# A change to a kernel

A Trainium2 kernel in Tile. Each change is traced through the code before it is run; then its result is given, and at the end why.

## The inputs

From the reference program:

~~~python
D_MODEL = 1024
BATCH = 1
SEQ = 1024
DEPTH = 2
CHUNK = 64
Q_BLOCK = 128
N_A_LAYERS = DEPTH // 2
N_B_LAYERS = DEPTH - N_A_LAYERS
HEAD_DIM = 64
FOX_HEADS = D_MODEL // HEAD_DIM
DIFF_HEADS = D_MODEL // (2 * HEAD_DIM)
DIFF_V_DIM = 2 * HEAD_DIM
D_FF = 2816
CONV_WIDTH = 3
ROPE_THETA = 10000.0
LN_EPS = 1e-5
RMS_EPS = 1e-5
DN_ALPHA = (2 * DEPTH) ** 0.25
DN_BETA = (8 * DEPTH) ** -0.25
kernel_name = 'yoco_fox_diffattn_convffn_deepnorm'
_drawn_inputs = setup_inputs
def setup_inputs(seed: int = 0) -> dict:
    key = jax.random.key(seed)
    ks = jax.random.split(key, 20)
    d = D_MODEL
    f32 = jnp.float32
    nrm = lambda k, shape, sc: jax.random.normal(k, shape, f32) * sc
    return {
        'x': jax.random.normal(ks[0], (BATCH, SEQ, d), f32),
        'a_w_in': nrm(ks[1], (N_A_LAYERS, d, 3 * d + FOX_HEADS), d ** -0.5),
        'a_b_f': jax.random.uniform(ks[2], (N_A_LAYERS, FOX_HEADS), f32, 1.0, 6.0),
        'a_w_out': nrm(ks[3], (N_A_LAYERS, d, d), DN_BETA * d ** -0.5),
        'kv_w': nrm(ks[4], (d, 2 * DIFF_HEADS * HEAD_DIM + DIFF_HEADS * DIFF_V_DIM), d ** -0.5),
        'b_w_q': nrm(ks[5], (N_B_LAYERS, d, 2 * DIFF_HEADS * HEAD_DIM), d ** -0.5),
        'b_lambda': nrm(ks[6], (N_B_LAYERS, 4, HEAD_DIM), 0.1),
        'b_subln_g': 1.0 + nrm(ks[7], (N_B_LAYERS, DIFF_V_DIM), 0.02),
        'b_w_out': nrm(ks[8], (N_B_LAYERS, DIFF_HEADS * DIFF_V_DIM, d), DN_BETA * d ** -0.5),
        'ffn_w_in': nrm(ks[9], (DEPTH, d, 2 * D_FF), d ** -0.5),
        'ffn_conv_w': nrm(ks[10], (DEPTH, CONV_WIDTH, 2 * D_FF), CONV_WIDTH ** -0.5),
        'ffn_conv_b': nrm(ks[11], (DEPTH, 2 * D_FF), 0.02),
        'ffn_w_out': nrm(ks[12], (DEPTH, D_FF, d), DN_BETA * D_FF ** -0.5),
        'ln_attn_g': 1.0 + nrm(ks[13], (DEPTH, d), 0.02),
        'ln_attn_b': nrm(ks[14], (DEPTH, d), 0.02),
        'ln_ffn_g': 1.0 + nrm(ks[15], (DEPTH, d), 0.02),
        'ln_ffn_b': nrm(ks[16], (DEPTH, d), 0.02),
    }
def setup_inputs(seed=0):
    import zlib
    import numpy as np
    out = dict(_drawn_inputs(seed))
    spreads = {}
    factors = {'b_subln_g': 8.0, 'ffn_conv_b': 5.87}
    for name, (base, spread) in spreads.items():
        noise = np.random.default_rng([zlib.crc32(name.encode()), seed]).standard_normal(out[name].shape)
        drawn = base * np.exp(spread * noise) if base else spread * noise
        out[name] = __import__('jax').numpy.asarray(drawn.astype(out[name].dtype))
    for name, factor in factors.items():
        out[name] = (out[name] * factor).astype(out[name].dtype)
    return out
~~~

## The kernel

This version passes the check below. Parts that the changes do not touch are left out, as marked.

~~~python
import math
from contextlib import ExitStack
import numpy as np
import concourse.bass as bass
from concourse import mybir
from concourse.masks import make_identity
from concourse._compat import with_exitstack
F32 = mybir.dt.float32
F32R = mybir.dt.float32r
AF = mybir.ActivationFunctionType
ALU = mybir.AluOpType
AX = mybir.AxisListType
PSUM = bass.MemoryType.PSUM
DRAM = bass.MemoryType.DRAM
P = 128
S = 1024
D = 1024
KT = D // P
NT = S // P
HD = 64
NHA = 16
NHB = 8
FF = 2816
NH = FF // P
# ... lines 25 to 28 left out
class Weave:
    def __init__(self):
        self.clock = 0.0
        self.at = {}
    def run(self, *streams):
        live = [dict(gen=g, total=t, ahead=a, done=0.0, cond=None) for g, t, a in streams]
        while live:
            best, when = None, None
            for st in live:
                r = st["cond"]() if st["cond"] else 0.0
                if r is None:
                    continue
                r = max(r, self.clock)
                key = (r, st["done"] / st["total"] - st["ahead"])
                if best is None or key < when:
                    best, when = st, key
            self.clock = when[0]
            best["cond"] = None
            c = next(best["gen"], None)
            if c is None:
                live.remove(best)
            elif callable(c):
                best["cond"] = c
            else:
                self.clock += c
                best["done"] += c
    def after(self, key, lat=0.0):
        return lambda: None if key not in self.at else self.at[key] + lat
def plain(gen):
    for _ in gen:
        pass
# ... lines 60 to 66 left out
def trunk_kernel(ctx, tc, A):
# ... lines 68 to 71 left out
    def pools(*names, side=None):
        st = ExitStack()
        kw = {"side": side} if side else {}
        return st, [st.enter_context(tc.tile_pool(name=n, bufs=1, reuse_waits="tile", **kw)) for n in names]
    const = ctx.enter_context(tc.tile_pool(name="const", bufs=1))
    wpool = ctx.enter_context(tc.tile_pool(name="wpool", bufs=3))
    sm = ctx.enter_context(tc.tile_pool(name="sm", bufs=6))
    psum = ctx.enter_context(tc.tile_pool(name="psum", bufs=2, space=PSUM))
    dram = ctx.enter_context(tc.tile_pool(name="dram", bufs=1, space=DRAM))
    ident = const.tile([P, P], F32, name="ident")
    make_identity(nc, ident)
    ident_r = const.tile([P, P], F32R, name="ident_r")
    nc.vector.tensor_copy(ident_r, ident)
    mask_f = const.tile([P, P], F32, name="mask_f")
    mask_a = const.tile([P, P], F32R, name="mask_a")
# ... lines 87 to 90 left out
    mask_b = const.tile([P, 64], F32R, name="mask_b")
# ... lines 92 to 94 left out
    mhalf = const.tile([P, 1], F32, name="mhalf")
    nc.gpsimd.memset(mhalf, -0.5)
    qk_scale = const.tile([P, 1], F32, name="qk_scale")
    nc.vector.memset(qk_scale[0:HD], -0.125)
    nc.vector.memset(qk_scale[HD:P], 1.0)
    xh = [None, None]
    xl = [None, None]
    def new_x(pool):
        for s in range(2):
            xh[s] = pool.tile([P, KT, 512], F32R, name=f"xh{s}", tag=f"xh{s}")
            xl[s] = pool.tile([P, KT, 512], F32R, name=f"xl{s}", tag=f"xl{s}")
    def xcols(parts, k, t0, n):
        s, o = divmod(t0, 512)
        return parts[s][:, k, o:o + n]
    def round_to(eng, out, in_):
        if eng == "act":
            nc.scalar.copy(out, in_)
        elif eng == "dve":
# ... lines 113 to 118 left out
    def split_w(src, eng, n=1024, into=None):
        raw = wpool.tile([P, n], F32, name="raw", tag="raw", bufs=2)
        nc.sync.dma_start(out=raw, in_=src)
        if into is None:
            into = (wpool.tile([P, n], F32R, name="whi", tag="whi"), wpool.tile([P, n], F32R, name="wlo", tag="wlo"))
        round_to(eng[0], into[0], raw)
        sub(eng[1], into[1], raw, f32(into[0]))
        return into
    def mm3_steps(ps, pairs, every, cost):
        n = 3 * len(pairs)
        i = 0
        for lh, ll, rh, rl in pairs:
            for a, b in ((lh, rh), (lh, rl), (ll, rh)):
                nc.tensor.matmul(ps, a, b, start=(i == 0), stop=(i == n - 1))
                i += 1
                if i % every == 0:
                    yield every * cost
    def mm3(ps, pairs):
        plain(mm3_steps(ps, pairs, 3, 0.0))
    def x_half(w, s):
        return [(w[0][:, k * P:(k + 1) * P], w[1][:, k * P:(k + 1) * P], xh[s][:, k, :], xl[s][:, k, :])
                for k in range(KT)]
    def layer_norm(y, g_bc, b_bc):
        st = sm.tile([P, 2, 6], F32, name="st", tag="st", bufs=3)
        for h in range(2):
            nc.vector.bn_stats(st[:, h, :], y[:, h * 512:(h + 1) * 512])
        mv = sm.tile([P, 2], F32, name="mv", tag="mv", bufs=3)
        nc.vector.bn_aggr(mv, st.rearrange("p a b -> p (a b)"))
        rs = sm.tile([P, 1], F32, name="rs", tag="rs", bufs=3)
        nc.gpsimd.tensor_scalar(rs, mv[:, 1:2], 1.0, EPS, ALU.mult, ALU.add)
        nc.gpsimd.tensor_tensor(rs, rs, mhalf, ALU.pow)
        nm = sm.tile([P, 1], F32, name="nm", tag="nm", bufs=3)
        nc.gpsimd.tensor_scalar(nm, mv[:, 0:1], rs, -1.0, ALU.mult, ALU.mult)
        nc.scalar.activation(y, y, AF.Identity, bias=nm, scale=rs)
        nc.vector.tensor_tensor(y, y, g_bc, ALU.mult)
        nc.vector.tensor_tensor(y, y, b_bc, ALU.add)
    def x_from(y, t):
        s, o = divmod(t * P, 512)
        for g in range(2):
            ps = psum.tile([P, 4, P], F32, name="tps", tag="T")
            for k in range(4):
                nc.tensor.transpose(ps[:, k, :], y[:, (4 * g + k) * P:(4 * g + k + 1) * P], ident)
            hi = xh[s][:, 4 * g:4 * g + 4, o:o + P]
            lo = xl[s][:, 4 * g:4 * g + 4, o:o + P]
            nc.scalar.copy(hi, ps)
# ... lines 164 to 214 stand in the diff
                for s in range(2):
# ... lines 216 to 223 stand in the diff
                        mm3(us[half][:, s * 512:(s + 1) * 512], x_half(ws[half], s))
            ts = []
            for half in range(2):
                c = i + half * NH
                u = us[half]
                t = fp.tile([P, S], F32, name="t", tag="t", bufs=3)
                nc.scalar.activation(t, u, AF.Identity, bias=cb[:, c:c + 1], scale=cw[:, 2, c:c + 1])
                for j in (1, 2):
                    nc.vector.scalar_tensor_tensor(t[:, j:], u[:, :S - j], cw[:, 2 - j, c:c + 1], t[:, j:],
                                                   ALU.mult, ALU.add)
                ts.append(t)
            nc.scalar.activation(ts[0], ts[0], AF.Silu)
            nc.vector.tensor_tensor(ts[0], ts[0], ts[1], ALU.mult)
            hi = fp.tile([P, S], F32R, name="hh", tag="hh", bufs=4)
            lo = fp.tile([P, S], F32R, name="hl", tag="hl", bufs=4)
            round_to("act", hi, ts[0])
            sub("gps", lo, ts[0], f32(hi))
            return hi, lo
        def down(c, hs, first, wide):
            ws = []
            for n, i in enumerate(c):
                into = None if n >= 2 else (fp.tile([P, D], F32R, name="w2hi", tag="w2hi", bufs=2),
                                            fp.tile([P, D], F32R, name="w2lo", tag="w2lo", bufs=2))
                ws.append(split_w(A["w2"][layer, i], ("act", "gps"), into=into))
            for t in range(NT):
                tt = slice(t * P, (t + 1) * P)
                if wide:
                    ps = psum.tile([P, S], F32, name="dn", tag="S")
                for h in range(2):
                    cc = slice(h * 512, (h + 1) * 512)
                    o = ps[:, cc] if wide else psum.tile([P, 512], F32, name="dn", tag="D" if h else "T")
                    mm3(o, [(hs[n][0][:, tt], hs[n][1][:, tt], ws[n][0][:, cc], ws[n][1][:, cc])
                            for n in range(len(c))])
                    if first:
                        nc.vector.scalar_tensor_tensor(Y[t][:, cc], Y[t][:, cc], ALPHA, o, ALU.mult, ALU.add)
                    elif not wide:
                        nc.vector.tensor_tensor(Y[t][:, cc], Y[t][:, cc], o, ALU.add)
                if wide:
                    nc.vector.tensor_tensor(Y[t], Y[t], ps, ALU.add)
                yield t
        chunks = [(2 * i, 2 * i + 1) for i in range(NH // 2 - 2)] + [tuple(range(NH - 4, NH))]
        prev = None
        for n, c in enumerate(chunks):
            hs = [hidden(c[0])]
            if prev:
# ... lines 269 to 274 stand in the diff
            new_x(xp)
# ... lines 276 to 282 stand in the diff
    def fox(xp, pool, top):
        oT_d = dram.tile([KT, P, S], F32, name="oTd")
        q_d = [dram.tile([HD, 2, S], F32R, name=f"qd{h}") for h in range(NHA)]
        k_d = [dram.tile([HD, 2, S], F32R, name=f"kd{h}") for h in range(NHA)]
        v_d = [dram.tile([P, 4, NT, P], F32R, name=f"vd{g}") for g in range(NHA // 4)]
        c_d = dram.tile([NHA, S], F32, name="cd")
        PT = 5
        scratch = lambda shape, nm: pool.tile(shape, F32, name=nm, tag="pt", bufs=PT)
        def load_x(s, k):
            raw = scratch([P, 512], "xraw")
            nc.sync.dma_start(out=raw, in_=A["xT"][:, k, s * 512:(s + 1) * 512])
# ... lines 294 to 301 stand in the diff
            src = A["av0"] if g == 0 else A["av"]
            wv = []
            for c in range(0, KT, per):
                m = min(per, KT - c) * n
                i = c // per if g == 0 else 2 * (g - 1) + c // per
                wv.append(split_w(src[i, :, :m], ("gps", "gps"), m))
                if g == 0 and c == 0:
                    for k in range(3):
                        load_x(0, k)
            if g == 0:
                for s, k in [(0, k) for k in range(3, KT)] + [(1, k) for k in range(KT)]:
                    load_x(s, k)
                bc_row(bf_bc, A["b_f"])
            def prs(t, ks):
                out = []
                for k in ks:
                    w, o = wv[k // per], (k % per) * n
                    out.append((xcols(xh, k, t * P, P), xcols(xl, k, t * P, P), w[0][:, o:o + n], w[1][:, o:o + n]))
                return out
            first = []
            if g == 0:
                first = [psum.tile([P, 512], F32, name="vp", tag="D" if t < 2 else "T") for t in range(4)]
                for k in range(KT):
                    for t in range(4):
                        (lh, ll, rh, rl), = prs(t, [k])
                        for i, (a, b) in enumerate(((lh, rh), (lh, rl), (ll, rh))):
                            nc.tensor.matmul(first[t][:, :n], a, b, start=k == 0 and i == 0, stop=k == KT - 1 and i == 2)
            for t in range(NT):
                if first:
                    ps = first.pop(0)
                    yield 24 * 116
                else:
                    ps = psum.tile([P, 512], F32, name="vp", tag="D")
                    yield from mm3_steps(ps[:, :n], prs(t, range(KT)), 8, 116 if g == 0 else 109)
                if g == 0:
                    nc.vector.tensor_tensor(fz[:, t, :], ps[:, 256:n], bf_bc, ALU.add)
                vt = const.tile([P, 4, 2, HD], F32R, name="vt", tag="vt", bufs=2)
# ... lines 339 to 344 left out
        def gates():
            n = NT * NHA
            z = fz.rearrange("p t h -> p (t h)")
            na, u, e, r, l = (scratch([P, n], f"g{i}") for i in range(5))
            nc.vector.scalar_tensor_tensor(na, z, -1.0, z, ALU.mult, ALU.min)
            nc.scalar.activation(e, na, AF.Exp)
            nc.vector.tensor_scalar(u, e, 1.0, None, ALU.add)
            nc.scalar.activation(l, u, AF.Ln)
            nc.vector.tensor_scalar(na, u, -1.0, None, ALU.add)
            nc.vector.tensor_tensor(e, e, na, ALU.subtract)
            nc.vector.reciprocal(r, u)
            nc.vector.tensor_tensor(e, e, r, ALU.mult)
            nc.vector.tensor_tensor(l, l, e, ALU.add)
            nc.vector.tensor_scalar(z, z, 0.0, None, ALU.min)
            nc.vector.tensor_tensor(z, z, l, ALU.subtract)
            ps = psum.tile([P, S], F32, name="gps", tag="S")
            for t in range(NT):
                nc.tensor.transpose(ps[:NHA, t * P:(t + 1) * P], fz[:, t, :], ident)
            ls = scratch([NHA, S], "ls")
            nc.vector.tensor_copy(ls, ps[:NHA, :])
            one = scratch([NHA, S], "one")
            nc.vector.memset(one, 1.0)
            c = scratch([NHA, S], "c")
            nc.vector.tensor_tensor_scan(out=c, data0=one, data1=ls, initial=0.0, op0=ALU.mult, op1=ALU.add)
            nc.sync.dma_start(out=c_d, in_=c)
        def qk(h):
            w = split_w(A["aqk"][h], ("gps", "gps"))
            hl = top.tile([P, 2, S], F32R, name="hl", tag="hl")
            for s in range(2):
                cs = slice(s * 512, (s + 1) * 512)
                ps = psum.tile([P, 512], F32, name="pj", tag="D")
                yield from mm3_steps(ps, x_half(w, s), 6, 216)
                nc.scalar.mul(hl[:, 0, cs], ps, qk_scale)
                nc.vector.scalar_tensor_tensor(hl[:, 1, cs], ps, qk_scale, f32(hl[:, 0, cs]), ALU.mult, ALU.subtract)
                move(out=q_d[h][:, :, cs], in_=hl[0:HD, :, cs])
                move(out=k_d[h][:, :, cs], in_=hl[HD:P, :, cs])
                end = W.clock
                if s == 1:
# ... lines 383 to 388 stand in the diff
            kb = pool.tile([P, S], F32R, name="kb", tag="kb", bufs=2)
            move(out=q2, in_=q_d[h].rearrange("p l s -> (p l) s"))
            for n, kk in enumerate((ka, kb)):
                move(out=kk, in_=k_d[h][:, n:n + 1, :].broadcast_to([HD, 2, S]))
            vv = pool.tile([P, NT, P], F32R, name="vv", tag="vv", bufs=3)
            move(out=vv, in_=v_d[h // 4][:, h % 4, :, :])
            cbc = pool.tile([P, S], F32, name="cbc", tag="cb", bufs=2)
            bc_row(cbc, c_d[h])
            if h % 2 == 0:
                oTs[h // 2] = pool.tile([P, S], F32, name="oT", tag="oT", bufs=2)
            return q2, ka, kb, cbc, vv, oTs[h // 2]
        def scores(i, q2, ka, kb, cbc):
            w = (i + 1) * P
            ps = psum.tile([P, S], F32, name="sc", tag="S")
            for c0 in range(0, w, 512):
                n = min(512, w - c0)
                dg = c0 + n == w
                nc.tensor.matmul(ps[:, c0:c0 + n], q2[:, i * P:w], ka[:, c0:c0 + n], start=True, stop=False)
                nc.tensor.matmul(ps[:, c0:c0 + n], q2[:, i * P:w], kb[:, c0:c0 + n], start=False, stop=not dg)
                if dg:
                    nc.tensor.matmul(ps[:, w - P:w], ident_r, mask_a, start=False, stop=True)
            pt = scratch([P, S], "pt")
            mn = sm.tile([P, 1], F32, name="mn", tag="mn")
            nc.vector.tensor_tensor_reduce(out=pt[:, :w], in0=ps[:, :w], in1=cbc[:, :w], op0=ALU.add,
                                           op1=ALU.min, scale=1.0, scalar=3e38, accum_out=mn)
            rs = sm.tile([P, 1], F32, name="rsum", tag="rsum")
            nc.scalar.activation(pt[:, :w], pt[:, :w], AF.Exp, bias=mn, scale=-1.0, accum_out=rs)
            rr = sm.tile([P, 1], F32, name="rr", tag="rr")
            nc.vector.reciprocal(rr, rs)
            nc.gpsimd.tensor_scalar(pt[:, :w], pt[:, :w], rr, 1.0, ALU.mult, ALU.mult)
            return pt
        def value(h, j, pts, vv, oT):
            pv = psum.tile([P, 256], F32, name="pv", tag="D")
# ... lines 422 to 442 left out
            for g in range(j + 1):
                if g >= 2:
                    yield lambda: wait[0][2]
                    down(*wait.pop(0)[:2])
# ... lines 447 to 449 left out
                wait.append((g, ts, r))
            while wait:
                yield lambda: wait[0][2]
                down(*wait.pop(0)[:2])
# ... lines 454 to 459 left out
            if h == NHA - 1:
                nc.sync.dma_start(out=oT_d[h // 2, :, c], in_=oT[:, c])
            elif h % 2 == 1 and j == NT // 2 - 1:
                nc.sync.dma_start(out=oT_d[h // 2], in_=oT)
        heads = {}
        def score_stream():
            for h in range(NHA):
                if h == 0:
                    yield W.after(("qk", 0), 7000)
                    heads[0] = load(0)
                q2, ka, kb, cbc, vv, oT = heads[h]
                for i in range(NT):
                    if i == 4 and h + 1 < NHA:
                        yield W.after(("qk", h + 1), 2000)
                        heads[h + 1] = load(h + 1)
                    u = h * 4 + i // 2
                    n = h * NT + i
                    if i % 2 == 0 and u >= 2:
                        yield W.after(("val", u - 2))
                    if n >= 2:
                        yield W.after(("sfree", n - 2))
                    W.at["sm", u, i % 2] = (scores(i, q2, ka, kb, cbc), W.clock)
                    cost = 108 * (i + 1) + 107
                    W.at["sfree", n] = W.clock + cost + 400 + 160 * (i + 1)
                    W.at["smt", u, i % 2] = W.clock + cost + 1500 + 600 * (i + 1)
                    yield cost
        def value_stream():
            for u in range(NHA * 4):
                h, j = divmod(u, 4)
                for q in range(2):
                    yield W.after(("smt", u, q))
                pts = [W.at["sm", u, q][0] for q in range(2)]
                yield from value(h, j, pts, heads[h][4], heads[h][5])
                W.at["val", u] = W.clock
        def dense():
            yield from v_group(0)
            gates()
            yield from qk(0)
            for g in range(4):
                nxt = v_group(g + 1) if g < 3 else iter(())
                for h in range(4 * g + 1, min(4 * g + 5, NHA)):
                    yield from take(nxt, 8)
                    if h == 4 * g + 4:
# ... lines 503 to 523 stand in the diff
            wv[0] = [split_w(A["bv"][2 * p + n], ("gps", "gps") if p > 1 else ("act", "dve")) for n in range(2)]
        for t in tiles:
            ps = psum.tile([P, 256], F32, name="vp", tag="D")
            prs = []
            for k in range(KT):
                w, o = wv[0][k // 4], (k % 4) * 256
                prs.append((xcols(xh, k, t * P, P), xcols(xl, k, t * P, P), w[0][:, o:o + 256], w[1][:, o:o + 256]))
            yield from mm3_steps(ps, prs, 8, 109)
            vt = const.tile([P, 2, 2, P], F32R, name="vt", tag="vt", bufs=2)
            src = ps.rearrange("p (h d) -> p h d", h=2)
            nc.scalar.copy(vt[:, :, 0, :], src)
            nc.vector.tensor_tensor(vt[:, :, 1, :], src, f32(vt[:, :, 0, :]), ALU.subtract)
# ... lines 536 to 547 stand in the diff
        bc_row(lp, A["lam"])
        lr = const.tile([P, 2], F32, name="lr")
        lj = big.tile([P, HD], F32, name="lj", tag="pt", bufs=5)
        for m in range(2):
            nc.vector.tensor_tensor_reduce(out=lj, in0=lp[:, 2 * m * HD:(2 * m + 1) * HD],
                                           in1=lp[:, (2 * m + 1) * HD:(2 * m + 2) * HD], op0=ALU.mult, op1=ALU.add,
                                           scale=1.0, scalar=0.0, accum_out=lr[:, m:m + 1])
        nc.scalar.activation(lr, lr, AF.Exp)
        nlam = const.tile([P, 1], F32, name="nlam")
        nc.vector.tensor_tensor(nlam, lr[:, 1:2], lr[:, 0:1], ALU.subtract)
        nc.vector.tensor_scalar(nlam, nlam, -LAMBDA_INIT, None, ALU.add)
        gsub = const.tile([P, 1], F32, name="gsub")
        nc.sync.dma_start(out=gsub, in_=A["subln"])
        nc.vector.tensor_scalar(gsub, gsub, 1.0 - LAMBDA_INIT, None, ALU.mult)
        def b_qk(h):
# ... lines 563 to 570 stand in the diff
                    ps = psum.tile([P, 512], F32, name="pj", tag="D")
                    yield from mm3_steps(ps, x_half(w, s), 6, 216)
                    nc.scalar.mul(tr[0:HD, cs], ps[HD:P, :], c)
                    nc.scalar.mul(tr[HD:P, cs], ps[0:HD, :], c)
                    nc.vector.scalar_tensor_tensor(t[:, cs], ps, c, cosT[:, cs], ALU.mult, ALU.mult)
                    nc.gpsimd.tensor_tensor(tr[:, cs], tr[:, cs], sinT[:, cs], ALU.mult)
                    nc.vector.tensor_tensor(t[:, cs], t[:, cs], tr[:, cs], ALU.add)
                    nc.scalar.copy(hl[:, 0, cs], t[:, cs])
                    nc.vector.tensor_tensor(hl[:, 1, cs], t[:, cs], f32(hl[:, 0, cs]), ALU.subtract)
                    for b in range(2):
                        move(out=(q_d if is_q else k_d)[h][:, b, :, cs], in_=hl[b * HD:(b + 1) * HD, :, cs])
                    end = W.clock
                    if s == 1 and is_q:
                        W.at["qk", h] = end
                    yield lambda: end + 900
        def load(h):
            kas, kbs = [], []
            for m in range(2):
                ka = big.tile([P, S], F32R, name="ka", tag="ka", bufs=3)
                kb = big.tile([P, S], F32R, name="kb", tag="kb", bufs=3)
                rows = k_d[h][32 * m:32 * m + 32].rearrange("c b l s -> (c b) l s")
                for n, kk in enumerate((ka, kb)):
                    move(out=kk, in_=rows[:, n:n + 1, :].broadcast_to([HD, 2, S]))
                kas.append(ka)
                kbs.append(kb)
            vv = big.tile([P, NT, 2, P], F32R, name="vv", tag="vv", bufs=2)
            move(out=vv.rearrange("p t a d -> p t (a d)"), in_=v1_d[h // 2][:, h % 2, :, :])
            return kas, kbs, vv
        def load_q(h, i):
            q2s = []
            for m in range(2):
                q2 = big.tile([P, 256], F32R, name="q2", tag="q2", bufs=4)
                rows = q_d[h][32 * m:32 * m + 32].rearrange("c b l s -> (c b l) s")
                move(out=q2, in_=rows[:, i * P:i * P + 256])
                q2s.append(q2)
            return q2s
        def scores(i, q, ka, kb):
# ... lines 608 to 618 left out
            pt = big.tile([P, S], F32, name="pt", tag="pt", bufs=5)
# ... lines 620 to 629 left out
        def value(h, i, pt, vv):
            pv = psum.tile([P, 2, P], F32, name="pv", tag="D")
# ... lines 632 to 651 left out
            for g in range(0, nk, 4):
                ts, r = up(g)
                yield 109 * min(4, nk - g)
                wait.append((g, ts, r))
            while wait:
                yield lambda: wait[0][2]
                g, ts, _ = wait.pop(0)
# ... lines 659 to 672 left out
        def out_stream():
            for h in range(NHB):
                for i in range(NT):
                    yield W.after(("o", h, i))
                    tp = psum.tile([P, P], F32, name="otp", tag="T")
                    nc.tensor.transpose(tp, outs.pop((h, i)), ident)
                    ot = pool.tile([P, P], F32, name="ot", tag="ot", bufs=2)
                    nc.scalar.mul(ot, tp, gsub)
                    nc.sync.dma_start(out=oT_d[h, :, i * P:(i + 1) * P], in_=ot)
                    W.at["out", h, i] = W.clock
                    yield 109
        outs, heads = {}, {}
        def score_stream():
            for h in range(NHB):
                if h == 0:
                    yield W.after(("qk", 0), 7000)
# ... lines 689 to 691 left out
                for i in range(NT):
                    if i == 4 and h + 1 < NHB:
                        yield W.after(("qk", h + 1), 2000)
                        heads[h + 1] = load(h + 1)
                    n = h * NT + i
                    if i % 2 == 0 and n + 2 < NHB * NT:
                        heads[(n + 2) // NT, (i + 2) % NT] = load_q((n + 2) // NT, (i + 2) % NT)
                    if n >= 2:
                        yield W.after(("val", n - 2))
                    got = []
                    for m in range(2):
                        if n:
                            yield W.after(("sfree", n - 1, m))
                        q = heads[h, i - i % 2][m][:, (i % 2) * P:(i % 2 + 1) * P]
                        got.append(scores(i, q, kas[m], kbs[m]))
                        cost = 108 * (i + 1) + 60
                        W.at["sfree", n, m] = W.clock + cost + 600 + 300 * (i + 1)
                        yield cost
                    W.at["sm", n] = combine(i, *got)
                    W.at["smt", n] = W.clock + 1500 + 600 * (i + 1)
        def value_stream():
            for h in range(NHB):
                for i in range(NT):
                    n = h * NT + i
                    yield W.after(("smt", n))
                    if n >= 2:
                        yield W.after(("out", (n - 2) // NT, (n - 2) % NT))
                    yield from value(h, i, W.at["sm", n], heads[h][2])
                    W.at["val", n] = W.clock
        def dense():
            clock = lambda: W.clock
            yield from b_v(0, clock, range(6, NT))
            yield from b_qk(0)
            for p in range(NHB // 2):
                nxt = b_v(p + 1, clock) if p < NHB // 2 - 1 else iter(())
                for h in range(2 * p + 1, min(2 * p + 3, NHB)):
                    yield from take(nxt, 16)
                    if h == 2 * p + 2:
# ... lines 730 to 756 stand in the diff
        pend.append((y, t))
        if t:
            x_from(*pend.pop(0))
# ... lines 760 to 779 stand in the diff
        return w.reshape(k // P, P, m // n, n).transpose(2, 1, 0, 3).reshape(m // n, P, (k // P) * n)
    def vcols(w):
        return w.reshape(2, 4, P, -1, 256).transpose(3, 0, 2, 1, 4).reshape(-1, P, 1024)
    def pair(a, b):
        k = a.shape[0]
        return np.stack([a.reshape(k, -1, HD), b.reshape(k, -1, HD)], 2).reshape(k, -1)
    def halves(w):
        k = w.shape[0]
        return w.reshape(k, 2, NHB, 2, HD // 2).transpose(0, 2, 3, 1, 4).reshape(k, -1)
    aw, kv, bq = i["a_w_in"][0], i["kv_w"], i["b_w_q"][0]
    lg, lb, fg, fb = i["ln_attn_g"], i["ln_attn_b"], i["ln_ffn_g"], i["ln_ffn_b"]
    w0 = np.concatenate([aw[:, 2 * D:2 * D + 256], aw[:, 3 * D:]], 1).reshape(KT, P, -1)
    w0 = np.concatenate([w0, np.zeros_like(w0[:1])])
    av0 = w0.reshape(3, 3, P, -1).transpose(0, 2, 1, 3).reshape(3, P, -1)
    inv = (1.0 / (np.float32(10000.0) ** (np.arange(0, HD, 2, dtype=np.float32) / np.float32(HD)))).astype(np.float32)
    ang = np.arange(S, dtype=np.float32)[None, :] * inv[:, None]
    cos, sin = np.cos(ang), np.sin(ang)
    out = {
        "xT": i["x"][0].T.reshape(KT, P, S).transpose(1, 0, 2),
        "x": i["x"][0],
        "aqk": cols(pair(aw[:, 0:D], aw[:, D:2 * D]), P),
        "av0": av0,
        "av": vcols(aw[:, 2 * D + 256:3 * D]),
        "b_f": i["a_b_f"][0],
        "awo": i["a_w_out"][0].reshape(KT, P, D),
        "bk": cols(halves(kv[:, 0:1024]), P),
        "bq": cols(halves(bq), P),
        "bv": vcols(kv[:, 1024:2048]),
        "lam": i["b_lambda"][0].reshape(-1),
        "subln": i["b_subln_g"][0].reshape(P, 1),
        "bwo": i["b_w_out"][0].reshape(KT, P, D),
        "w1": np.stack([cols(i["ffn_w_in"][n], P) for n in range(2)]),
        "w2": i["ffn_w_out"].reshape(2, NH, P, D),
        "cw": i["ffn_conv_w"].reshape(2, 3, 2 * NH, P).transpose(0, 3, 1, 2),
        "cb": i["ffn_conv_b"].reshape(2, 2 * NH, P).transpose(0, 2, 1),
        "lnp": np.stack([lg[0], lb[0], fg[0], fb[0], lg[1], lb[1], fg[1], fb[1]]),
        "cosT": np.concatenate([cos, cos, cos, cos]),
        "sinT": np.concatenate([-sin, -sin, sin, sin]),
    }
    return {k: np.ascontiguousarray(v) for k, v in out.items()}
def kernel(**inputs):
    import concourse.bacc as _bacc
    import concourse.tile as _tile
    from concourse.bass_utils import run_bass_kernel_spmd as _run
# ... lines 824 to 828 left out
    aps["out"] = nc.dram_tensor("out_0_dram", (S, D), F32, kind="ExternalOutput").ap()
# ... lines 830 to 832 left out
    return r.results[0]["out_0_dram"].reshape(1, S, D)
~~~

## The check

Each version is built for the chip and then run in the instruction-level simulator with its race detector on. The run must end, and the outputs must be finite and agree with the reference within bounds. A version can fail by a data race, a semaphore race, a deadlock, NaN or inf, wrong values, a read of memory that it has not written, or a refusal by the build. The simulator fills memory that was never written with NaN and refuses most reads of bytes that still belong to an earlier tile. Tile gives a tile its slot at its first write; tiles of one tag take their slots in the order in which the code first writes them, while other ready work may be reordered; a deadlock over slots is found when the kernel is built.

## Change 1, to the kernel above

~~~diff
--- before.py
+++ after.py
@@ -164,51 +164,64 @@
             nc.vector.tensor_tensor(lo, ps, f32(hi), ALU.subtract)
     def bc_row(dst, src):
         nc.sync.dma_start(out=dst, in_=src.partition_broadcast(P))
-    def out_proj(W, xp, w_src, oT_d, parts, res, x_d, ready, yw, gb):
-        yield W.after("dense")
-        ws = []
-        for s in range(2):
-            hi = xp.tile([P, 4, D], F32R, name=f"wo_hi{s}", tag=f"xh{s}")
-            lo = xp.tile([P, 4, D], F32R, name=f"wo_lo{s}", tag=f"xl{s}")
-            for k in range(4):
-                split_w(w_src[4 * s + k], ("gps", "dve"), into=(hi[:, k, :], lo[:, k, :]))
-                ws.append((hi[:, k, :], lo[:, k, :]))
-        g_bc, b_bc = gb()
-        for t in range(NT):
-            yield ready(t)
+    class OutProj:
+        def __init__(self, xp, w_src, oT_d, parts, res, x_d, y, g_bc, b_bc, ln):
+            self.xp, self.w_src, self.oT_d, self.parts, self.res, self.x_d = xp, w_src, oT_d, parts, res, x_d
+            self.y, self.g_bc, self.b_bc, self.ln = y, g_bc, b_bc, ln
+        def start(self):
+            self.ws = []
+            for s in range(2):
+                hi = self.xp.tile([P, 4, D], F32R, name=f"wo_hi{s}", tag=f"xh{s}")
+                lo = self.xp.tile([P, 4, D], F32R, name=f"wo_lo{s}", tag=f"xl{s}")
+                for k in range(4):
+                    split_w(self.w_src[4 * s + k], ("gps", "dve"), into=(hi[:, k, :], lo[:, k, :]))
+                    self.ws.append((hi[:, k, :], lo[:, k, :]))
+            bc_row(self.g_bc, A["lnp"][self.ln])
+            bc_row(self.b_bc, A["lnp"][self.ln + 1])
+        def tile(self, t):
             oraw = wpool.tile([P, KT, P], F32, name="oraw", tag="raw", bufs=2)
-            src = oT_d[:, :, t * P:(t + 1) * P].rearrange("k p s -> p k s")
-            for k0, k1 in parts:
+            src = self.oT_d[:, :, t * P:(t + 1) * P].rearrange("k p s -> p k s")
+            for k0, k1 in self.parts:
                 nc.sync.dma_start(out=oraw[:, k0:k1, :], in_=src[:, k0:k1, :])
             oh = wpool.tile([P, KT, P], F32R, name="oh", tag="whi")
             ol = wpool.tile([P, KT, P], F32R, name="ol", tag="wlo")
             round_to("act", oh, oraw)
             sub("dve", ol, oraw, f32(oh))
-            y = yw(t)
-            nc.sync.dma_start(out=y, in_=res[t])
+            y = self.y[t % 2]
+            nc.sync.dma_start(out=y, in_=self.res[t])
             for h in range(2):
                 ps = psum.tile([P, 512], F32, name="op", tag="D")
                 c = slice(h * 512, (h + 1) * 512)
-                yield from mm3_steps(ps, [(oh[:, k, :], ol[:, k, :], ws[k][0][:, c], ws[k][1][:, c])
+                yield from mm3_steps(ps, [(oh[:, k, :], ol[:, k, :], self.ws[k][0][:, c], self.ws[k][1][:, c])
                                           for k in range(KT)], 6, 216)
                 nc.vector.scalar_tensor_tensor(y[:, c], y[:, c], ALPHA, ps, ALU.mult, ALU.add)
-            layer_norm(y, g_bc, b_bc)
-            nc.sync.dma_start(out=x_d[t], in_=y)
-    def ffn(layer, xp, yp, fp, x_src, tail):
-        cw = fp.tile([P, 3, 2 * NH], F32, name="cw")
-        cb = fp.tile([P, 2 * NH], F32, name="cb")
-        g_bc = yp.tile([P, D], F32, name="g_bc")
-        b_bc = yp.tile([P, D], F32, name="b_bc")
-        order = range(NT) if layer == 0 else range(NT - 1, -1, -1)
-        Y = {t: yp.tile([P, D], F32, name=f"y{t}") for t in order}
+            layer_norm(y, self.g_bc, self.b_bc)
+            nc.sync.dma_start(out=self.x_d[t], in_=y)
+        def stream(self, W, ready):
+            yield W.after("dense")
+            self.start()
+            for t in range(NT - 2):
+                yield ready(t)
+                yield from self.tile(t)
+    def ffn(layer, op, xp, y_lo, rest, tail):
+        Y = {t: y_lo[0].tile([P, D], F32, name=f"y{t}") for t in range(y_lo[1])}
         new_x(xp)
-        for t in range(NT):
-            nc.sync.dma_start(out=Y[t], in_=x_src[t])
-        nc.sync.dma_start(out=cw, in_=A["cw"][layer])
-        nc.sync.dma_start(out=cb, in_=A["cb"][layer])
+        for t in range(y_lo[1]):
+            nc.sync.dma_start(out=Y[t], in_=op.x_d[t])
+        plain(op.tile(NT - 2))
         for t in range(4):
             x_from(Y[t], t)
+        plain(op.tile(NT - 1))
+        x_from(Y[4], 4)
+        fp = yp = cw = cb = None
+        def late_y():
+            for t in range(5, NT):
+                if t in Y:
+                    x_from(Y[t], t)
+                elif t >= NT - 2:
+                    x_from(op.y[t % 2], t)
         def hidden(i):
+            nonlocal fp, yp, cw, cb
             ws = [split_w(A["w1"][layer, i + half * NH], ("act", "dve")) for half in range(2)]
             us = [psum.tile([P, S], F32, name="u", tag="S") for half in range(2)]
             if i == 0:
@@ -216,8 +229,15 @@
                     for half in range(2):
                         mm3(us[half][:, s * 512:(s + 1) * 512], x_half(ws[half], s))
                     if s == 0:
-                        for t in range(4, NT):
-                            x_from(Y[t], t)
+                        late_y()
+                        fp, yp = rest()
+                        cw = fp.tile([P, 3, 2 * NH], F32, name="cw")
+                        cb = fp.tile([P, 2 * NH], F32, name="cb")
+                        nc.sync.dma_start(out=cw, in_=A["cw"][layer])
+                        nc.sync.dma_start(out=cb, in_=A["cb"][layer])
+                        for t in range(y_lo[1], NT):
+                            Y[t] = yp.tile([P, D], F32, name=f"y{t}")
+                            nc.sync.dma_start(out=Y[t], in_=op.x_d[t])
             else:
                 for half in range(2):
                     for s in range(2):
@@ -269,6 +289,8 @@
                 plain(down(*prev, False))
             hs += [hidden(i) for i in c[1:]]
             prev = (c, hs, n == 0)
+        g_bc = yp.tile([P, D], F32, name="g_bc")
+        b_bc = yp.tile([P, D], F32, name="b_bc")
         bc_row(g_bc, A["lnp"][4 * layer + 2])
         bc_row(b_bc, A["lnp"][4 * layer + 3])
         if layer == 0:
@@ -276,7 +298,6 @@
         for t in down(*prev, True):
             layer_norm(Y[t], g_bc, b_bc)
             tail(t, Y[t])
-        return Y
     x1_d = [dram.tile([P, D], F32, name=f"x1d{t}") for t in range(NT)]
     x2_d = [dram.tile([P, D], F32, name=f"x2d{t}") for t in range(NT)]
     x3_d = [dram.tile([P, D], F32, name=f"x3d{t}") for t in range(NT)]
@@ -294,8 +315,8 @@
             round_to("act", xh[s][:, k, :], raw)
             sub("dve", xl[s][:, k, :], raw, f32(xh[s][:, k, :]))
         new_x(xp)
-        bf_bc = const.tile([P, NHA], F32, name="bf_bc")
-        fz = const.tile([P, NT, NHA], F32, name="fz")
+        bf_bc = pool.tile([P, NHA], F32, name="bf_bc")
+        fz = pool.tile([P, NT, NHA], F32, name="fz")
         def v_group(g):
             n = 256 + (NHA if g == 0 else 0)
             per = 3 if g == 0 else 4
@@ -383,6 +404,7 @@
                     W.at["qk", h] = end
                 yield lambda: end + 1400
         oTs = {}
+        W = Weave()
         def load(h):
             q2 = pool.tile([P, S], F32R, name="q2", tag="q2", bufs=2)
             ka = pool.tile([P, S], F32R, name="ka", tag="ka", bufs=2)
@@ -503,21 +525,13 @@
                         yield from nxt
                     yield from qk(h)
             W.at["dense"] = W.clock
-        def gb():
-            g_bc = top.tile([P, D], F32, name="g_bc")
-            b_bc = top.tile([P, D], F32, name="b_bc")
-            bc_row(g_bc, A["lnp"][0])
-            bc_row(b_bc, A["lnp"][1])
-            return g_bc, b_bc
-        W = Weave()
-        hl2 = []
-        def yw(t):
-            if not hl2:
-                hl2.append(top.tile([P, 2, D], F32, name="yw", tag="hl"))
-            return hl2[0][:, t % 2, :]
+        y = top.tile([P, 2, D], F32, name="yw", tag="hl")
+        op = OutProj(xp, A["awo"], oT_d, ((0, KT - 1), (KT - 1, KT)), [A["x"][t * P:(t + 1) * P, :] for t in range(NT)],
+                     x1_d, [y[:, 0, :], y[:, 1, :]], top.tile([P, D], F32, name="g_bc"),
+                     top.tile([P, D], F32, name="b_bc"), 0)
         W.run((dense(), 250000.0, 0.12), (score_stream(), 16 * 4750.0, 0.0), (value_stream(), 16 * 8700.0, 0.0),
-              (out_proj(W, xp, A["awo"], oT_d, ((0, KT - 1), (KT - 1, KT)), [A["x"][t * P:(t + 1) * P, :] for t in range(NT)], x1_d,
-                        lambda t: W.after(("val", 60 + t // 2), 6000), yw, gb), 83000.0, -2.0))
+              (op.stream(W, lambda t: W.after(("val", 60 + t // 2), 6000)), 83000.0, -2.0))
+        return op
     v1_d = [dram.tile([P, 2, NT, 2 * P], F32R, name=f"b_v{p}") for p in range(NHB // 2)]
     def b_v(p, clock, tiles=range(NT), wv=[None]):
         if tiles[0] == 0:
@@ -536,12 +550,12 @@
             move(out=v1_d[p][:, :, t, :], in_=vt.rearrange("p h a d -> p h (a d)"))
             end = clock()
             yield lambda end=end: end + 1000
-    def diff(xp, pool, big):
+    def diff(xp, pool, big, keep):
         oT_d = dram.tile([KT, P, S], F32, name="oT2d")
         q_d = [dram.tile([HD, 2, 2, S], F32R, name=f"b_qd{h}") for h in range(NHB)]
         k_d = [dram.tile([HD, 2, 2, S], F32R, name=f"b_kd{h}") for h in range(NHB)]
-        cosT = pool.tile([P, S], F32, name="cosT", tag="cosT")
-        sinT = pool.tile([P, S], F32, name="sinT", tag="sinT")
+        cosT = keep.tile([P, S], F32, name="cosT", tag="cosT")
+        sinT = keep.tile([P, S], F32, name="sinT", tag="sinT")
         nc.sync.dma_start(out=cosT, in_=A["cosT"])
         nc.sync.dma_start(out=sinT, in_=A["sinT"])
         lp = big.tile([P, 4 * HD], F32, name="lp", tag="pt", bufs=5)
@@ -563,8 +577,8 @@
             for src, is_q in ((A["bk"], False), (A["bq"], True)):
                 w = split_w(src[h], ("act", "dve") if h == 0 else ("gps", "gps"))
                 c = -0.125 if is_q else 1.0
-                t = pool.tile([P, S], F32, name="rt", tag="rt")
-                tr = pool.tile([P, S], F32, name="rr_", tag="rr_")
+                t = keep.tile([P, S], F32, name="rt", tag="rt")
+                tr = keep.tile([P, S], F32, name="rr_", tag="rr_")
                 hl = pool.tile([P, 2, S], F32R, name="hl", tag="hl")
                 for s in range(2):
                     cs = slice(s * 512, (s + 1) * 512)
@@ -730,27 +744,30 @@
                         yield from nxt
                     yield from b_qk(h)
             W.at["dense"] = W.clock
-        def gb():
-            g_bc = pool.tile([P, D], F32, name="g_bc", tag="cosT")
-            b_bc = pool.tile([P, D], F32, name="b_bc", tag="sinT")
-            bc_row(g_bc, A["lnp"][4])
-            bc_row(b_bc, A["lnp"][5])
-            return g_bc, b_bc
         W = Weave()
-        yt = [pool.tile([P, D], F32, name="yw", tag=n) for n in ("rt", "rr_")]
-        yw = lambda t: yt[t % 2]
+        op = OutProj(xp, A["bwo"], oT_d, ((0, KT),), x2_d, x3_d, [], None, None, 4)
+        def finish():
+            op.y = [keep.tile([P, D], F32, name="yw", tag=n) for n in ("rt", "rr_")]
+            op.g_bc = keep.tile([P, D], F32, name="g_bc", tag="cosT")
+            op.b_bc = keep.tile([P, D], F32, name="b_bc", tag="sinT")
+            yield from op.stream(W, lambda t: W.after(("out", NHB - 1, t), 5000))
         W.run((dense(), 250000.0, 0.12), (score_stream(), 8 * 9300.0, 0.0), (value_stream(), 8 * 11700.0, 0.0),
-              (out_stream(), 64 * 109.0, 0.0),
-              (out_proj(W, xp, A["bwo"], oT_d, ((0, KT),), x2_d, x3_d, lambda t: W.after(("out", NHB - 1, t), 5000), yw, gb),
-               83000.0, -2.0))
-    st_x, (xp,) = pools("x_a", side="right")
-    st_a, (pool, top) = pools("att_a", "att_a2")
-    fox(xp, pool, top)
+              (out_stream(), 64 * 109.0, 0.0), (finish(), 83000.0, -2.0))
+        return op
+    st_xa, (xp,) = pools("x_a", side="right")
+    st_top, (top,) = pools("att_a2", side="right")
+    st_a, (pool,) = pools("att_a")
+    op = fox(xp, pool, top)
     st_a.close()
-    st_x.close()
-    st_f, (fp,) = pools("ffn_a", side="right")
-    st_x, (xp,) = pools("x_b")
-    st_y, (yp,) = pools("y_a")
+    st_xb, (xp,) = pools("x_b")
+    st_y, (y_lo,) = pools("y_a")
+    open_f = []
+    def rest_a():
+        st_top.close()
+        st_xa.close()
+        st, ps = pools("ffn_a", "y_a2", side="right")
+        open_f.append(st)
+        return ps
     pend = []
     def tail_a(t, y):
         nc.sync.dma_start(out=x2_d[t], in_=y)
@@ -760,20 +777,27 @@
         if t == NT - 1:
             plain(b_v(0, lambda: 0.0, range(0, 6)))
             x_from(*pend.pop(0))
-    ffn(0, xp, yp, fp, x1_d, tail_a)
+    ffn(0, op, xp, (y_lo, 6), rest_a, tail_a)
+    open_f.pop().close()
     st_y.close()
-    st_f.close()
+    st_k, (keep,) = pools("b_keep")
+    st_l, (pool,) = pools("att_b2")
     st_r, (big,) = pools("att_b1", side="right")
-    st_l, (pool,) = pools("att_b2")
-    diff(xp, pool, big)
+    op = diff(xp, pool, big, keep)
     st_l.close()
     st_r.close()
-    st_x.close()
-    st_r, (xp,) = pools("x_c", side="right")
-    st_l, (fp, yp) = pools("ffn_b", "y_b")
-    ffn(1, xp, yp, fp, x3_d, lambda t, y: nc.sync.dma_start(out=A["out"][t * P:(t + 1) * P, :], in_=y))
-    st_l.close()
-    st_r.close()
+    st_xc, (xp,) = pools("x_c", side="right")
+    st_y, (y_lo,) = pools("y_b", side="right")
+    def rest_b():
+        st_k.close()
+        st_xb.close()
+        st, ps = pools("ffn_b", "y_b2")
+        open_f.append(st)
+        return ps
+    ffn(1, op, xp, (y_lo, 5), rest_b, lambda t, y: nc.sync.dma_start(out=A["out"][t * P:(t + 1) * P, :], in_=y))
+    open_f.pop().close()
+    st_y.close()
+    st_xc.close()
 def _layout(i):
     def cols(w, n):
         k, m = w.shape
~~~

### Trace

**1. Hunks in order.**
- `out_proj` becomes class `OutProj`: `start` (wo tiles in tags `xh*`/`xl*`, LN rows), `tile(t)` (tags `raw`, `whi`, `wlo`, PSUM `D`, `y[t % 2]`), and `stream` for t = 0..5.
- `ffn` takes `op, xp, y_lo, rest`. Y is split between two pools, tiles 6 and 7 of the projection run inside `ffn`, and `late_y` replaces the loop over `x_from`.
- `cw`, `cb` and the remaining Y tiles are made inside `hidden(0)`, after `rest()`.
- `g_bc`, `b_bc` are made after the chunk loop; `return Y` goes.
- `bf_bc`, `fz` move from `const` to `pool`.
- `W = Weave()` moves up in `fox`.
- `fox` builds `op` with `yw` on tag `hl` of `top`.
- `diff` puts `cosT`, `sinT`, `rt`, `rr_` in `keep`; `finish` sets `op.y`, `g_bc`, `b_bc`.
- The pool stacks at the bottom are reordered.

**2. Stream in `fox`.** `stream` yields `W.after("dense")`, runs `start()`, then t = 0..5 with y[0], y[1], ..., y[1]. Is `yw` on tag `hl` able to block a `qk` tile made later? The slot is given at first write. The first write is the `nc.sync.dma_start(out=y, in_=self.res[t])` after "dense", so after every `hl` of `qk`. The order by tag holds. The wo tiles overwrite `xh*` of x_a after the last `qk` reads, with Tile's waits between. `W` is bound before `load` and before any generator runs.

**3. `finish` in `diff`.** It may be entered before dense ends, since its first condition is None. It then only calls `keep.tile`, which writes nothing; the writes come in `start()` and `tile(t)`, behind `yield W.after("dense")`. `OutProj` methods read `self.y`, `self.g_bc` at call time, so the later assignment is seen. This one closes there.

**4. Pool stacks.**
- Left, layer 0: att_a opens and closes, then x_b, y_a. Right: x_a, att_a2; `rest_a` closes att_a2 then x_a and opens ffn_a, y_a2. At the end ffn_a's stack closes on the right and y_a on the left, leaving x_b.
- Layer 1: left x_b, b_keep, att_b2; att_b2 closes. Right att_b1 closes, then x_c, y_b. `rest_b` closes b_keep, x_b and opens ffn_b, y_b2 on the left.

All closes are last-in-first-out on each side.

**5. Space at the tightest point**, the head of `ffn(0)`, before `rest_a`.
- x_a: 4 tiles of 8·512·4 = 65536. x_b: 65536.
- top: hl 8192 + 4096 + 4096 = 16384. y_a: 6·4096 = 24576.
- wpool: raw 2·4096, whi 3·4096, wlo 3·4096 = 32768.

Sum 204800. Printed const tiles: ident, ident_r, mask_f, mask_a 4·512 = 2048, mask_b 256, vt 2·2048 = 4096, and five [P,1] or [P,2] tiles at 32 bytes = 160, in all 6560. sm: st 3·64, mv, rs, nm 3·32 each, mn, rsum, rr 6·32 each = 1056. Total 212416 against about 212,800, so about 400 bytes are left. Lines 87 to 90 and 92 to 94, and the middles of the attention functions, are left out, so the total is not complete. Moving `bf_bc` (64) and `fz` (512) out of const saves 576 bytes here. No refusal follows from printed lines, though the margin is thin.

**6. Head of `ffn(0)`.** `new_x(xp)` now names x_b tiles, while `op.ws` holds views of x_a tiles, still open. Y[0..5] load from `x1_d[0..5]`, written by the stream. `plain(op.tile(6))` writes op.y[0], `x_from` runs for t = 0..3, `op.tile(7)` writes op.y[1], and then `x_from(Y[4], 4)`. Layer norm writes y before the `x1_d[t]` DMA and before the later `x_from`, so a read of y sees the normalised values.

**7. `late_y` in layer 0.** Y has keys 0..5.
- t = 5: `t in Y`, `x_from(Y[5], 5)`.
- t = 6: `t >= 6`, `x_from(op.y[0], 6)`.
- t = 7: `x_from(op.y[1], 7)`.

Columns 0..511 of xh[1] are filled: t = 4 gives 0..127, t = 5 gives 128..255, t = 6 gives 256..383, t = 7 gives 384..511. `rest_a` then closes top and x_a, whose last readers are traced already. Y[6], Y[7] come from `x1_d`, written in step 6.

**8. `late_y` in layer 1.** The call is `ffn(1, op, xp, (y_lo, 5), rest_b, ...)`, so `range(y_lo[1])` gives Y keys 0..4 only. Is tile 5 transposed anywhere?
- Head: `for t in range(4): x_from(Y[t], t)`, then `x_from(Y[4], 4)`.
- `late_y`, t = 5: `if t in Y` is false; `elif t >= NT - 2` asks 5 >= 6, false. Nothing is done.
- t = 6 and 7 go through `op.y[0]`, `op.y[1]`.
- After `rest()`, `for t in range(5, 8)` allocates Y[5] and only loads it from `x3_d[5]`; no `x_from` follows.

So xh[1][:, :, 128:256] and xl[1][:, :, 128:256] of the x_c tiles have no writer.

**9. Who reads those columns.** In `hidden(0)` the s = 1 trip runs `mm3(us[half][:, 512:1024], x_half(ws[half], 1))`, and `x_half` passes `xh[s][:, k, :]`, all 512 columns. Could older contents be valid? `new_x(xp)` took fresh tiles from pool x_c, opened after att_b1 closed on the right side. Those bytes are either never written (NaN) or still an att_b1 tile's. Both are refused as reads. No schedule changes it, because no `x_from` for tile 5 exists.

**10. Remaining places.** `fp`, `yp` are set by `nonlocal` before `t = fp.tile(...)` in `hidden(0)`, and before `down` or `g_bc` uses them. `cw`, `cb` are loaded before the first activation that reads them. The late_y transposes use tag `T`, while the open `u` tiles hold tag `S`, so no PSUM slot is shared. In layer 1 the head of `ffn` takes 65536·2 + 16384 + 20480, less than in step 5.

**11. Weighing.** The unwritten quarter of xh[1]/xl[1] in layer 1 is certain on every schedule and is met at the first s = 1 matmul of `hidden(0)`. A space refusal remains only possible, from unseen const tiles. The forecast is a refused read of memory that was never written or belongs to an earlier tile.

Verdict before the run: it reads memory that it has not written, or goes out of bounds (chance of passing: 4 in 100).

### Result

The version read memory that it had not written, or went out of bounds.

~~~text
RuntimeError: Attempt to read data for sbuf tensor xh1_18640 (id: 2911) accessed memory that's potentially conflicting with
  - kb_17326 (line 604, id: 2646)
~~~

## Trying a fix

Steps 8 and 9 found it: `(y_lo, 5)` leaves tile 5 without an `x_from`. `xh1_18640` (no id of its own shown) is layer 1's `xh[1]`; part of its unwritten quarter still belongs to `kb_17326`, line 604, id 2646. Tile 5 needs loading before `late_y`.

~~~diff
--- before.py
+++ after.py
@@ -795,5 +795,5 @@
         open_f.append(st)
         return ps
-    ffn(1, op, xp, (y_lo, 5), rest_b, lambda t, y: nc.sync.dma_start(out=A["out"][t * P:(t + 1) * P, :], in_=y))
+    ffn(1, op, xp, (y_lo, 6), rest_b, lambda t, y: nc.sync.dma_start(out=A["out"][t * P:(t + 1) * P, :], in_=y))
     open_f.pop().close()
     st_y.close()
~~~

`Y[5]` is loaded from `x3_d[5]`, and `late_y` transposes it before the s = 1 matmuls. `y_b` grows by 4096 bytes: 65536·2 + 16384 + 24576 beside the shared pools, equal to layer 0's head, which the build accepted. `y_b2` gives one tile back, so the later total stays. The remaining risk is a second fault that the refused read hid. Chance of passing: 92 in 100.

The patched version passed the check.

The run confirms the cause for the simulator; the patched version was not run on a chip. It cures the fault: `5 in Y` becomes true, and tile 5 is loaded and transposed before its columns are read. No part of the change is given up; one tile moves from `y_b2` to `y_b`, and no other place needs mending. The try's "no id of its own shown" is false: the message gives `xh1_18640` id 2911.

## Why change 1 failed

The code itself settles the rule: every column that a matmul reads needs a writer, and `x_half(ws[half], 1)` passes all 512. Before the change, `for t in range(4, NT)` covered every tile that the loop over the first four left, because all eight `Y` tiles existed and were loaded at the head of `ffn`. A chip would be harmed too (not run), since the second layer would take leftover bytes as tile 5's inputs.

The trace in hindsight. The forecast was right. Step 8 decided it by running `late_y` with five keys, and step 9 followed the gap to its reader. Recounted: 204800 + 6560 + 1056 = 212416, leaving about 400 of about 212,800, and the other sums hold as well. Step 9 leaves open whether those bytes were never written or still belonged to an earlier tile. The version fails either way. Step 5 rested on left-out const lines. The results settle that doubt: the failing version was built and reached a read in the second layer, and the patched version, whose second layer asks at that head for as much as the first, passed.

To carry over. When a loop over all tiles is split between a dictionary of resident tiles and a fixed tail, run every index through both branches for each caller's count, and check that the union covers all columns the next matmul reads.
